# Start-up of the fox/retention trunk: input loads regrouped on the sync queue, gain columns packed with the transposed activations, and the first attention blocks reordered on all engines

A Trainium2 kernel in raw Bass, reviewed for correctness before it was run.

## The reference

~~~python
import jax, jax.numpy as jnp
from jax import lax
import numpy as np
D_MODEL = 2048
BATCH = 1
SEQ = 256
DEPTH = 2
N_MIXERS = 2
FOX_HEADS = 16
FOX_HEAD_DIM = D_MODEL // FOX_HEADS
RET_HEADS = 8
RET_QK_DIM = D_MODEL // RET_HEADS
RET_V_DIM = 2 * RET_QK_DIM
D_FF = 4 * D_MODEL
Q_BLOCK = 128
RET_CHUNK = 128
RMS_EPS = 1e-6
ROPE_BASE = 10000.0
N_FOX = (DEPTH + 1) // 2
N_RET = DEPTH // 2
kernel_name = "fox_retnet_hybrid_trunk"
def rmsnorm(x, g):
    x32 = x.astype(jnp.float32)
    y = x32 * lax.rsqrt(jnp.mean(jnp.square(x32), axis=-1, keepdims=True) + RMS_EPS)
    return (y * g.astype(jnp.float32)).astype(x.dtype)
def fox_mixer(h, wq, wk, wv, wf, bf, wo):
    B, S, _ = h.shape
    H, dh = FOX_HEADS, FOX_HEAD_DIM
    def heads(w):
        return (h @ w).reshape(B, S, H, dh).transpose(0, 2, 1, 3).astype(jnp.float32)
    q = heads(wq) * (dh ** -0.5)
    k = heads(wk)
    v = heads(wv)
    log_f = jax.nn.log_sigmoid((h @ wf + bf).astype(jnp.float32))
    c = jnp.cumsum(log_f, axis=1).transpose(0, 2, 1)
    nb = S // Q_BLOCK
    q_blocks = q.reshape(B, H, nb, Q_BLOCK, dh).transpose(2, 0, 1, 3, 4)
    c_blocks = c.reshape(B, H, nb, Q_BLOCK).transpose(2, 0, 1, 3)
    k_pos = jnp.arange(S)
    def one_block(args):
        qi, ci, bi = args
        q_pos = bi * Q_BLOCK + jnp.arange(Q_BLOCK)
        logits = jnp.einsum('bhqd,bhkd->bhqk', qi, k) + ci[..., None] - c[:, :, None, :]
        logits = jnp.where(k_pos[None, :] <= q_pos[:, None], logits, -jnp.inf)
        p = jax.nn.softmax(logits, axis=-1)
        return jnp.einsum('bhqk,bhkd->bhqd', p, v)
    o = lax.map(one_block, (q_blocks, c_blocks, jnp.arange(nb)))
    o = o.transpose(1, 0, 3, 2, 4).reshape(B, S, H * dh)
    return o.astype(h.dtype) @ wo
def rotary(x, pos):
    half = x.shape[-1] // 2
    inv = ROPE_BASE ** (-jnp.arange(half, dtype=jnp.float32) / half)
    ang = pos[:, None] * inv[None, :]
    cos, sin = jnp.cos(ang), jnp.sin(ang)
    x1, x2 = x[..., :half], x[..., half:]
    return jnp.concatenate([x1 * cos - x2 * sin, x1 * sin + x2 * cos], axis=-1)
def retention_mixer(h, wq, wk, wv, wg, gn, wo):
    B, S, _ = h.shape
    H, dk, dv, C = RET_HEADS, RET_QK_DIM, RET_V_DIM, RET_CHUNK
    pos = jnp.arange(S, dtype=jnp.float32)
    q = (h @ wq).reshape(B, S, H, dk).transpose(0, 2, 1, 3).astype(jnp.float32)
    k = (h @ wk).reshape(B, S, H, dk).transpose(0, 2, 1, 3).astype(jnp.float32)
    v = (h @ wv).reshape(B, S, H, dv).transpose(0, 2, 1, 3).astype(jnp.float32)
    q = rotary(q, pos)
    k = rotary(k, pos) * (dk ** -0.5)
    log_gamma = jnp.log1p(-jnp.exp2(-5.0 - jnp.arange(H, dtype=jnp.float32)))
    idx = jnp.arange(C, dtype=jnp.float32)
    diff = idx[:, None] - idx[None, :]
    decay_in = jnp.where(diff >= 0,
                         jnp.exp(log_gamma[:, None, None] * jnp.maximum(diff, 0.0)), 0.0)
    q_decay = jnp.exp(log_gamma[:, None] * (idx + 1.0))[:, :, None]
    k_decay = jnp.exp(log_gamma[:, None] * (C - 1.0 - idx))[:, :, None]
    chunk_decay = jnp.exp(log_gamma * C)[:, None, None]
    nc = S // C
    qc = q.reshape(B, H, nc, C, dk).transpose(2, 0, 1, 3, 4)
    kc = k.reshape(B, H, nc, C, dk).transpose(2, 0, 1, 3, 4)
    vc = v.reshape(B, H, nc, C, dv).transpose(2, 0, 1, 3, 4)
    def step(state, xs):
        qi, ki, vi = xs
        inner = jnp.einsum('bhid,bhjd->bhij', qi, ki) * decay_in
        o = (jnp.einsum('bhij,bhje->bhie', inner, vi)
             + jnp.einsum('bhid,bhde->bhie', qi * q_decay, state))
        state = chunk_decay * state + jnp.einsum('bhjd,bhje->bhde', ki * k_decay, vi)
        return state, o
    state0 = jnp.zeros((B, H, dk, dv), jnp.float32)
    _, o = lax.scan(step, state0, (qc, kc, vc))
    o = o.transpose(1, 0, 3, 2, 4).reshape(B, S, H, dv)
    o = o * lax.rsqrt(jnp.mean(jnp.square(o), axis=-1, keepdims=True) + RMS_EPS)
    o = o.reshape(B, S, H * dv) * gn.astype(jnp.float32)
    gate = jax.nn.silu((h @ wg).astype(jnp.float32))
    return (gate * o).astype(h.dtype) @ wo
def sqrelu_mlp(h, w_up, w_down):
    return jnp.square(jax.nn.relu(h @ w_up)) @ w_down
def setup_inputs(seed: int = 0) -> dict:
    key = jax.random.key(seed)
    ks = jax.random.split(key, 24)
    D = D_MODEL
    def w(k, shape, fan_in):
        return jax.random.normal(k, shape, jnp.float32) * (fan_in ** -0.5)
    def gain(k, shape):
        return 1.0 + 0.05 * jax.random.normal(k, shape, jnp.float32)
    fd = FOX_HEADS * FOX_HEAD_DIM
    rk = RET_HEADS * RET_QK_DIM
    rv = RET_HEADS * RET_V_DIM
    return {
        "x": jax.random.normal(ks[0], (BATCH, SEQ, D), jnp.float32),
        "fox_norm": gain(ks[1], (N_FOX, D)),
        "fox_wq": w(ks[2], (N_FOX, D, fd), D),
        "fox_wk": w(ks[3], (N_FOX, D, fd), D),
        "fox_wv": w(ks[4], (N_FOX, D, fd), D),
        "fox_wf": w(ks[5], (N_FOX, D, FOX_HEADS), D),
        "fox_bf": jax.random.uniform(ks[6], (N_FOX, FOX_HEADS), jnp.float32, 1.0, 5.0),
        "fox_wo": w(ks[7], (N_FOX, fd, D), fd),
        "ret_norm": gain(ks[8], (N_RET, D)),
        "ret_wq": w(ks[9], (N_RET, D, rk), D),
        "ret_wk": w(ks[10], (N_RET, D, rk), D),
        "ret_wv": w(ks[11], (N_RET, D, rv), D),
        "ret_wg": w(ks[12], (N_RET, D, rv), D),
        "ret_gn": gain(ks[13], (N_RET, rv)),
        "ret_wo": w(ks[14], (N_RET, rv, D), rv),
        "mlp_norm": gain(ks[15], (DEPTH, D)),
        "mlp_up": w(ks[16], (DEPTH, D, D_FF), D),
        "mlp_down": w(ks[17], (DEPTH, D_FF, D), D_FF),
        "final_norm": gain(ks[18], (D,)),
    }
def reference(x, fox_norm, fox_wq, fox_wk, fox_wv, fox_wf, fox_bf, fox_wo,
              ret_norm, ret_wq, ret_wk, ret_wv, ret_wg, ret_gn, ret_wo,
              mlp_norm, mlp_up, mlp_down, final_norm):
    h = x
    for layer in range(DEPTH):
        j = layer // N_MIXERS
        if layer % N_MIXERS == 0:
            h = h + fox_mixer(rmsnorm(h, fox_norm[j]), fox_wq[j], fox_wk[j], fox_wv[j],
                              fox_wf[j], fox_bf[j], fox_wo[j])
        else:
            h = h + retention_mixer(rmsnorm(h, ret_norm[j]), ret_wq[j], ret_wk[j], ret_wv[j],
                                    ret_wg[j], ret_gn[j], ret_wo[j])
        h = h + sqrelu_mlp(rmsnorm(h, mlp_norm[layer]), mlp_up[layer], mlp_down[layer])
    return rmsnorm(h, final_norm)
_drawn_inputs = setup_inputs
def setup_inputs(seed=0):
    import zlib
    import numpy as np
    out = dict(_drawn_inputs(seed))
    spreads = {}
    factors = {'ret_gn': 3.155}
    for name, (base, spread) in spreads.items():
        noise = np.random.default_rng([zlib.crc32(name.encode()), seed]).standard_normal(out[name].shape)
        drawn = base * np.exp(spread * noise) if base else spread * noise
        out[name] = __import__('jax').numpy.asarray(drawn.astype(out[name].dtype))
    for name, factor in factors.items():
        out[name] = (out[name] * factor).astype(out[name].dtype)
    return out
~~~

## The kernel before

This version passed the check below.

Parts that the change does not touch are left out, as marked.

~~~python
from contextlib import ExitStack
import concourse.bass as bass
from concourse import mybir
from concourse.alu_op_type import AluOpType as ALU
F32 = mybir.dt.float32
F32R = mybir.dt.float32r
ACT = mybir.ActivationFunctionType
AX_X = mybir.AxisListType.X
P = 128
D = 2048
S = 256
TOKS = S // P
NB = 512
KT = D // P
PER_SLOT = 2
SLOTS = KT // PER_SLOT
SW = PER_SLOT * NB
RAW = 4
QUADS = D // NB
FOX_HEADS, FOX_DIM = 16, 128
HPG = NB // FOX_DIM
GROUPS = FOX_HEADS // HPG
RET_HEADS, RET_QK, RET_V = 8, 256, 512
RET_HALF = RET_HEADS // 2
D_FF = 8192
SUPER = D_FF // D
EPS = 1e-6
MASKED = -3e38
FOX_BLOCKS = GROUPS * 3 + QUADS
MLP_BLOCKS = SUPER * 2 * QUADS
RET_BLOCKS = 2 * (RET_HALF * 3 + QUADS)
WF_COLS = KT * 2 * FOX_HEADS
BLOCKS = FOX_BLOCKS + RET_BLOCKS + 2 * MLP_BLOCKS
PAIRS = MLP_BLOCKS // 2
RING = 6
RING_AT = SLOTS - RING
RING_FIRST = (4, 0)
RAW_MLP = 6
LOADS = 2 * SLOTS
SEVEN = 7
KT_SEVEN = 4
REST = SLOTS - KT_SEVEN // PER_SLOT
# ... lines 43 to 50 left out
MLP_TILES = tiles_before(PAIRS)
MLP_USED = MLP_TILES - 2 * PAIRS
# ... lines 53 to 62 left out
    while t < 0 and i > 0:
        i -= 1
        t += tiles_of(i)
    return (i, t) if t >= 0 else None
C_ID, C_TRI, C_ONE, C_MASK = 0, P, 2 * P, 3 * P
C_COS = C_MASK + 3 * P
C_SIN = C_COS + TOKS * P
C_PICK = C_SIN + TOKS * P
C_END = C_PICK + HPG
XT_PIECES = ((0, 1), (1, 2), (2, 4), (4, 8), (8, 12), (12, 16))
WARM = 5
LO_ROW = 32
C_ROWS = LO_ROW + HPG
class Tally:
    def __init__(self, *names):
        self.base = dict.fromkeys(names, 0)
        self.off = dict.fromkeys(names, 0)
    def __call__(self, name, more=0):
        base, off = self.base[name], self.off[name] + more
        return off if isinstance(base, int) and base == 0 else base + off
    def up(self, name, by=1):
        self.off[name] += by
    def loop(self, eng, n, body, **per_round):
        before, start = dict(self.base), dict(self.off)
        with eng.Fori(0, n) as i:
            for k, d in per_round.items():
                self.base[k] = i * d + before[k]
            body(i)
        moved = {k: self.off[k] - start[k] for k in self.off if self.off[k] != start[k]}
        assert moved == per_round, (moved, per_round)
        for k, d in per_round.items():
            self.base[k] = before[k]
            self.off[k] = start[k] + n * d
def build_trunk(nc, x, x_t, w_stream, gain_t, gains, gn, wf, bf, consts, decay, out):
    with ExitStack() as ctx:
        def sb(name, cols, dt=F32, parts=P):
            return ctx.enter_context(nc.sbuf_tensor(name, [parts, cols], dt))
        def sem(name):
            return ctx.enter_context(nc.semaphore(name))
        def pair(name):
            return [sem(f"{name}{t}") for t in range(TOKS)]
        h = sb("h", TOKS * D)
        xT_hi, xT_lo = sb("xT_hi", TOKS * D, F32R), sb("xT_lo", TOKS * D, F32R)
        aT_hi, aT_lo = sb("aT_hi", TOKS * D, F32R), sb("aT_lo", TOKS * D, F32R)
        raw = sb("raw", RAW * SW)
        w_hi, w_lo = sb("w_hi", SLOTS * SW, F32R), sb("w_lo", SLOTS * SW, F32R)
        const = sb("const", C_END)
        gain = sb("gain", D)
        gain_cols = sb("gain_cols", KT)
        stage = [sb(f"stage{t}", NB) for t in range(TOKS)]
        evac = [sb(f"evac{t}", NB) for t in range(TOKS)]
        wf_split = sb("wf_split", max(WF_COLS + P - 2 * FOX_HEADS, 6 * P), F32R)
        negc = wf_split[0:C_ROWS, 0:3 * P]
        pick = wf_split[0:C_ROWS, 3 * P:3 * P + HPG]
        stat = sb("stat", 160)
        scratch = sb("scratch", 21 * 256)
        log_f_group = sb("log_f_group", TOKS * C_ROWS)
        ident = const[:, C_ID:C_ID + P]
# ... lines 121 to 140 left out
        assert at[0] <= 160
        def cut(start, n):
            return scratch[:, start:start + n]
        kT, qT = cut(0, HPG * S), cut(1024, HPG * S)
        v_fox = [cut(2048 + t * NB, NB) for t in range(TOKS)]
        probs = [cut(3072 + b * 384, 384) for b in range(2)]
        pT = cut(3840, HPG * 384)
        wf_raw = cut(0, KT * FOX_HEADS)
        gate_z, gate_a, gate_e, gate_l, gate_m = (cut(3840 + 32 * n, 32) for n in range(5))
        gate_parts = cut(4096, TOKS * 2 * FOX_HEADS)
        gate_rows = scratch[0:2 * FOX_HEADS, 4352:4352 + S]
        log_f = sb("log_f", TOKS * FOX_HEADS)
        bias_f = cut(4672, FOX_HEADS)
        xT_raw = cut(KT * FOX_HEADS, KT * S)
        qkT = cut(0, 4 * S)
        v_hi, v_lo = ([part[:, (t + 1) * D - NB:(t + 1) * D] for t in range(TOKS)] for part in (aT_hi, aT_lo))
        gate_r = [cut(2048 + t * NB, NB) for t in range(TOKS)]
        inner = cut(3072, 384)
        inner_hi, inner_lo = wf_split[:, 0:3 * P], wf_split[:, 3 * P:6 * P]
        decay_t = cut(3456, 384)
        gn_t = cut(3840, RET_V)
        rot = cut(4352, 4 * S)
        y = raw
# ... lines 164 to 174 left out
        def bank(name):
            return ctx.enter_context(nc.psum_tensor(name, [P, NB], F32))
# ... lines 177 to 181 left out
        hi_made = sem("hi_made")
        lo_made = sem("lo_made")
        w_used = sem("w_used")
        acc_done = pair("acc_done")
        acc_out = pair("acc_out")
        staged = pair("staged")
        tr_done = pair("tr_done")
        tr_hi = pair("tr_hi")
        tr_out = pair("tr_out")
        gain_cols_in = sem("gain_cols_in")
        x_in = pair("x_in")
        xT_in = [sem(f"xT_in{n}") for n in range(len(XT_PIECES))]
        xT_hi_made, xT_made = sem("xT_hi_made"), sem("xT_made")
        half_in, half_hi, half_made = sem("half_in"), sem("half_hi"), sem("half_made")
        warm_set = sem("warm_set")
        gain_in = sem("gain_in")
        ident_in, const_in = sem("ident_in"), sem("const_in")
        wf_in, bias_in = sem("wf_in"), sem("bias_in")
        zeros_set = sem("zeros_set")
# ... lines 201 to 258 left out
        def wait_sum(eng, m, i, tau):
            eng.wait_ge(sum_made, 4 * sevens(m, i) + (TAU1, TAU3, TAU2, TAU4).index(tau) + 1)
        @block.sync
        def _(sp):
            def load_slot(s):
                if s >= RAW:
                    sp.wait_ge(lo_made, s - RAW + 1)
                sp.dma_start(raw[:, s % RAW * SW:(s % RAW + 1) * SW], w_stream[0, s]).then_inc(raw_in[s % RAW], 16)
            def load_xT(piece):
                c = slice(XT_PIECES[piece][0] * S, XT_PIECES[piece][1] * S)
                sp.dma_start(xT_raw[:, c], x_t[:, c]).then_inc(xT_in[piece], 16)
            def load_x(t):
                sp.dma_start(h[:, t * D:(t + 1) * D], x[t * P:(t + 1) * P, :]).then_inc(x_in[t], 16)
            sp.dma_start(raw[:, 0:NB], w_stream[0, 0][:, 0:NB]).then_inc(half_in, 16)
            sp.dma_start(raw[:, NB:SW], w_stream[0, 0][:, NB:SW]).then_inc(raw_in[0], 16)
            load_xT(2)
            for s in range(1, RAW):
                load_slot(s)
                load_xT(s + 2)
            load_slot(4)
            load_slot(5)
            load_x(0)
            load_slot(6)
            load_slot(7)
            sp.dma_start(wf_raw, wf).then_inc(wf_in, 16)
            load_x(1)
            sp.dma_start(const[:, 0:P], consts[:, 0:P]).then_inc(ident_in, 16)
            sp.dma_start(const[:, P:C_END], consts[:, P:C_END]).then_inc(const_in, 16)
            def load_blocks(first, last, before):
                with sp.Fori(first, last) as b:
                    for s in range(SLOTS):
                        sp.wait_ge(lo_made, b * SLOTS + (s - RAW + 1 - before * SLOTS))
                        sp.dma_start(raw[:, s % RAW * SW:(s % RAW + 1) * SW],
                                     w_stream[bass.ds(b, 1), s].rearrange("o p n -> (o p) n")
                                     ).then_inc(raw_in[s % RAW], 16)
            def load_mlp(m, first, blocks):
                for i in range(PAIRS):
                    for load in range(LOADS):
                        n = i * LOADS + load
                        if n < RAW:
                            sp.wait_ge(lo_made, blocks * SLOTS - RAW + n + 1)
                        elif n >= RAW_MLP:
                            b = n - RAW_MLP
                            sp.wait_ge(mlp_lo, tile_count(m, b // LOADS, last_tile_of_load(b // LOADS, b % LOADS)))
                        block, s = block_and_slot(i, load)
                        sp.dma_start(mlp_raw(i, load), w_stream[first + 2 * i + block, s]
                                     ).then_inc(mlp_raw_in[n % RAW_MLP], 16)
            load_blocks(1, FOX_BLOCKS, 0)
            load_mlp(0, FOX_BLOCKS, FOX_BLOCKS)
            b = FOX_BLOCKS + MLP_BLOCKS
            for s in range(SLOTS):
                if s < RAW:
                    n = (PAIRS * LOADS - 1 - s) // RAW_MLP * RAW_MLP + s
                    sp.wait_ge(mlp_lo, tile_count(0, n // LOADS, last_tile_of_load(n // LOADS, n % LOADS)))
                else:
                    sp.wait_ge(lo_made, FOX_BLOCKS * SLOTS + s - RAW + 1)
                sp.dma_start(raw[:, s % RAW * SW:(s % RAW + 1) * SW], w_stream[b, s]).then_inc(raw_in[s % RAW], 16)
            load_blocks(b + 1, b + RET_BLOCKS, MLP_BLOCKS)
            load_mlp(1, b + RET_BLOCKS, FOX_BLOCKS + RET_BLOCKS)
            sp.wait_ge(scaled_dve, 1)
            sp.dma_start(out[0:P, :], y[:, 0:D]).then_inc(stored, 16)
            for n in range(QUADS):
                if n < QUADS // 2:
                    sp.wait_ge(scaled_dve, 2 + n)
                else:
                    sp.wait_ge(scaled_act, n - QUADS // 2 + 1)
                c = slice(n * NB, (n + 1) * NB)
                sp.dma_start(out[P:2 * P, c], y[:, D + n * NB:D + (n + 1) * NB]).then_inc(stored, 16)
            sp.wait_ge(stored, 16 * (1 + QUADS))
        @block.gpsimd
        def _(pool):
            pool.memset(wf_split[:, WF_COLS:].bitcast(F32), 0.0).then_inc(zeros_set, 1)
            pool.memset(log_f_group[:, :], 0.0).then_inc(zeros_set, 1)
            pool.dma_start(bias_f, bf).then_inc(bias_in, 16)
            fox_staged = QUADS
            mlp_staged = SUPER * QUADS + QUADS
            ret_staged = RET_HEADS * 2 + QUADS
            last_use = [0, fox_staged, fox_staged + mlp_staged, fox_staged + mlp_staged + ret_staged]
            def load_gain(n):
                for t in range(TOKS):
                    wait(pool, staged[t], last_use[n])
                pool.dma_start(gain[:, :], gains[n]).then_inc(gain_in, 16)
            pool.wait_ge(lo_made, SLOTS)
            load_gain(0)
            load_gain(1)
            load_gain(2)
            T = Tally("head", "block")
            T.up("block", FOX_BLOCKS)
            pool.wait_ge(mlp_lo, MLP_TILES)
            def head(i):
                wait(pool, inner_made, T("head"))
                wait(pool, gated[1], T("head"))
                pool.dma_start(decay_t, decay[bass.ds(T("head"), 1)].rearrange("o p n -> (o p) n")
                               ).then_inc(table_in, 16)
                pool.dma_start(gn_t, gn[bass.ds(T("head"), 1)].rearrange("o p n -> (o p) n")
                               ).then_inc(table_in, 16)
                pool.wait_ge(table_in, T("head") * 32 + 32)
                for t in range(TOKS):
                    pool.wait_ge(acc_out[t], T("block") + 3)
                    pool.tensor_tensor(gate_r[t], gate_r[t], gn_t, ALU.mult).then_inc(gated[t], 1)
                T.up("head")
                T.up("block", 3)
# ... lines 361 to 366 left out
        def _(pe):
            T = Tally("block", "tr0", "tr1", "staged0", "staged1", "group", "ret_head")
            def product(lhs, tok, first, last, fresh=False):
                hi_t, lo_t = lhs
                for s in range(first, last):
# ... lines 372 to 375 left out
                    if tok == 0:
                        pe.wait_ge(lo_made, T("block") * SLOTS + (s + 1))
                    for kk in range(PER_SLOT):
                        kt = s * PER_SLOT + kk
# ... lines 380 to 466 left out
            def scores(j):
# ... lines 468 to 472 left out
                if j >= 2:
                    pe.wait_ge(score_out, T("group") * HPG + (j - 1))
                ones_at_j = pick[:, j:j + 1].broadcast_to([C_ROWS, P])
                q, k = qT[:, j * S:(j + 1) * S], kT[:, j * S:(j + 1) * S]
# ... lines 477 to 479 left out
            def transpose_probs(j):
                b = mix[j % 2]
                pe.wait_ge(probs_made, T("group") * HPG + (j + 1))
                if j >= 2:
                    pe.wait_ge(pT_out, T("group") * HPG + (j - 1))
                for part in range(3):
                    m = pe.transpose(b[:, part * P:(part + 1) * P], probs[j % 2][:, part * P:(part + 1) * P], ident)
                m.then_inc(pT_done, 1)
            def mix_values(tok, blocks_ago):
                pe.wait_ge(acc_out[tok], T("block", 1 - blocks_ago))
                pe.wait_ge(pT_out, T("group") * HPG)
                wait(pe, tr_out[tok], T(f"tr{tok}"))
                for j in range(HPG):
# ... lines 493 to 530 left out
                product(xT, 1, 7, 8)
                T.up("block")
            def mix_pending():
                mix_values(1, 1)
            for s in range(SLOTS):
                both_of_slot(mix, s)
            T.up("block")
            forget_gate()
            pe.wait_ge(ident_in, 16)
            pe.wait_ge(const_in, 16)
            both_of_slot(acc, 0)
            batch(0, by_act=True, blocks_ago=1)
            both_of_slot(acc, 1)
            k_pending()
            both_of_slot(acc, 2)
            turn_gate()
            both_of_slot(acc, 3)
            product(xT, 0, 4, 8)
            product(xT, 1, 4, 6)
            q_own_and_cum()
            product(xT, 1, 6, 8)
            T.up("block")
            def group_and_k(i):
                run_block(xT, k_pending, q_own_and_cum)
                v_block()
                run_block(xT, mix_pending, k_own)
            v_block()
            run_block(xT, mix_pending, k_own)
# ... lines 559 to 562 left out
            T.loop(pe, QUADS - 1, lambda i: run_block(aT, pending, own),
                   block=1, tr0=1, tr1=1, staged0=1, staged1=1)
            def products(bank, x_hi, x_lo, slot, kk, start=False, stop=False):
                c = slot_cols(slot, kk)
                pe.matmul(bank[:, :], x_hi, w_hi[:, c], start=start, stop=False, skip_group_check=True)
                pe.matmul(bank[:, :], x_hi, w_lo[:, c], start=False, stop=False, skip_group_check=True)
                return pe.matmul(bank[:, :], x_lo, w_hi[:, c], start=False, stop=stop, skip_group_check=True)
            def x_part(lhs, tok, kt):
                c = slice(tok * D + kt * P, tok * D + (kt + 1) * P)
                return lhs[0][:, c], lhs[1][:, c]
# ... lines 573 to 577 left out
            def block_sum(m, i, t, bank, parts, start, stop):
# ... lines 579 to 581 left out
                ins.then_inc(mlp_used, 1)
            def both_tokens(m, i, t, lhs, kt, half, start=(False, False)):
                banks, dones = ((acc[0], acc[1]), (x_done, z_done)) if half == 0 else ((sc[0], sc[1]), (e_done, w_done))
                last = t == last_tile(i, half)
# ... lines 586 to 698 left out
            def first_ret_block():
# ... lines 700 to 704 left out
                pending()
                pe.wait_ge(tr_out[0], T("tr0"))
                product(xT, 0, 6, 8)
                product(xT, 1, 0, 4)
                own()
                product(xT, 1, 4, 6)
                pe.wait_ge(tr_out[1], T("tr1"))
                product(xT, 1, 6, 8)
                T.up("block")
            def ret_half(first, last):
                first()
                T.loop(pe, RET_HALF - 1, ret_head, block=3, tr0=2, tr1=2, staged0=2, staged1=2, ret_head=1)
# ... lines 717 to 728 left out
        def _(act):
            T = Tally("block", "tr0", "tr1", "squared", "group", "ret_head", "norm", "relu")
            def split(first, last, block0=False):
                for s in range(first, last):
                    use = s // RAW + 1
                    if block0:
                        act.wait_ge(raw_in[s % RAW], 16 * use)
                    else:
                        act.wait_ge(raw_in[s % RAW], T("block") * (16 * SLOTS // RAW) + 16 * (SLOTS // RAW + use))
                        if s == SLOTS - 1:
                            act.wait_ge(acc_done[1], T("block", 1))
                        else:
                            act.wait_ge(w_used, T("block") * (SLOTS - 1) + (s + 1))
                    act.activation(w_hi[:, s * SW:(s + 1) * SW], raw[:, s % RAW * SW:(s % RAW + 1) * SW],
                                   ACT.Copy).then_inc(hi_made, 1)
            def batch_hi(tok, dst, quad):
                T.up(f"tr{tok}")
                act.wait_ge(tr_done[tok], T(f"tr{tok}"))
                act.activation(dst[:, bass.ds(quad * NB + tok * D, NB)], tr[tok][:, :],
                               ACT.Copy).then_inc(tr_hi[tok], 1)
            def batch_qk(tok, dst):
                act.wait_ge(tr_done[tok], T(f"tr{tok}", 1))
                act.activation(dst.rearrange("p (j s) -> p j s", j=4)[:, :, tok * P:(tok + 1) * P],
                               tr[tok][:, :].rearrange("p (j s) -> p j s", j=4), ACT.Copy).then_inc(tr_out[tok], 1)
                T.up(f"tr{tok}")
            def acc_to(tok, dst, func, scale):
                act.wait_ge(acc_done[tok], T("block", 1))
                act.activation(dst, acc[tok][:, :], func, scale=scale).then_inc(acc_out[tok], 1)
            def square(tok, quad):
                wait(act, squared, T("squared"))
                act.activation(evac[tok][:, :], h[:, bass.ds(quad * NB + tok * D, NB)], ACT.Square,
                               accum_out=sumsq[:, bass.ds(quad + tok * QUADS, 1)]).then_inc(squared, 1)
                T.up("squared")
            def roots():
                T.up("norm")
                act.wait_ge(mean_made, T("norm"))
                act.activation(root, mean_eps, ACT.Sqrt).then_inc(root_made, 1)
            def factor(t, col):
                return col[:, t:t + 1]
            def x_hi(kt):
                piece = [n for n, (first, end) in enumerate(XT_PIECES) if first <= kt < end][0]
                act.wait_ge(xT_in[piece], 16)
                if kt == 0:
                    act.wait_ge(gain_cols_in, 16)
                act.activation(xT_hi[:, :].rearrange("p (t d) -> p t d", t=TOKS)[:, :, kt * P:(kt + 1) * P],
                               xT_raw[:, kt * S:(kt + 1) * S].rearrange("p (t d) -> p t d", t=TOKS), ACT.Copy,
                               scale=gain_cols[:, kt:kt + 1]).then_inc(xT_hi_made, 1)
            act.dma_start(xT_raw[:, 0:S], x_t[:, 0:S]).then_inc(xT_in[0], 16)
            act.dma_start(gain_cols[:, :], gain_t).then_inc(gain_cols_in, 16)
            act.dma_start(xT_raw[:, S:2 * S], x_t[:, S:2 * S]).then_inc(xT_in[1], 16)
            act.wait_ge(warm_set, 1)
            act.activation(evac[0][:, 0:1], stage[0][:, 0:1], ACT.Copy)
            act.wait_ge(half_in, 16)
            act.activation(w_hi[:, 0:NB], raw[:, 0:NB], ACT.Copy).then_inc(half_hi, 1)
            x_hi(0)
            act.wait_ge(raw_in[0], 16)
            act.activation(w_hi[:, NB:SW], raw[:, NB:SW], ACT.Copy).then_inc(hi_made, 1)
            x_hi(1)
            for s in range(1, SLOTS):
                x_hi(2 * s)
                split(s, s + 1, block0=True)
                x_hi(2 * s + 1)
                if s >= 5:
                    act.wait_ge(x_in[0], 16)
                    square(0, s - 5)
            act.wait_ge(wf_in, 16)
            act.activation(wf_split[:, 0:WF_COLS].rearrange("p (k c h) -> p k c h", k=KT, c=2)[:, :, 0, :],
                           wf_raw.rearrange("p (k h) -> p k h", k=KT), ACT.Copy).then_inc(wf_hi_made, 1)
            square(0, 3)
            act.wait_ge(x_in[1], 16)
            for n in range(QUADS):
                split(n, n + 1)
                square(1, n)
            roots()
            def proj(scale, dst):
                acc_to(0, stage[0][:, :], ACT.Copy, factor(0, scale))
                split(0, 2)
                batch_qk(0, dst)
                split(2, 6)
                acc_to(1, stage[1][:, :], ACT.Copy, factor(1, scale))
                split(6, 8)
                T.up("block")
                batch_qk(1, dst)
            def exponentials(j):
                act.wait_ge(score_out, T("group") * HPG + (j + 1))
                b, p = 2 * (j % 2), probs[j % 2]
                act.activation(p[:, 0:P], p[:, 0:P], ACT.Exp, bias=row_max[:, b:b + 1],
                               accum_out=row_sum[:, b:b + 1])
                act.activation(p[:, P:3 * P], p[:, P:3 * P], ACT.Exp, bias=row_max[:, b + 1:b + 2],
                               accum_out=row_sum[:, b + 1:b + 2]).then_inc(exp_made, 1)
            def probs_T(j):
                act.wait_ge(pT_done, T("group") * HPG + (j + 1))
                act.activation(pT[:, j * 384:(j + 1) * 384], mix[j % 2][:, 0:384], ACT.Copy).then_inc(pT_out, 1)
            def q_and_v(g):
                proj(rstd_q, qT)
                exponentials(0)
                exponentials(1)
                probs_T(0)
                acc_to(0, v_fox[0], ACT.Copy, factor(0, rstd))
                exponentials(2)
                probs_T(1)
                exponentials(3)
                split(0, 1)
                probs_T(2)
                split(1, 3)
                probs_T(3)
                split(3, 4)
                batch_hi(0, aT_hi, g)
                split(4, 7)
                acc_to(1, v_fox[1], ACT.Copy, factor(1, rstd))
                split(7, 8)
                T.up("block")
                T.up("group")
                batch_hi(1, aT_hi, g)
            def group_and_k(g):
                q_and_v(g)
                proj(rstd, kT)
            act.wait_ge(norm_made, 1)
            for t in range(TOKS):
                act.wait_ge(acc_done[t], 1)
                act.activation(stage[t][:, :], mix[t][:, :], ACT.Copy, scale=factor(t, rstd)).then_inc(acc_out[t], 1)
            split(4, 5)
            batch_qk(0, kT)
            split(5, 7)
            batch_qk(1, kT)
            split(7, 8)
            T.up("block")
            act.wait_ge(gate_zed, 1)
            act.activation(gate_e, gate_a, ACT.Exp, scale=-1.0).then_inc(gate_exp, 1)
            act.wait_ge(gate_exp, 1)
            act.activation(gate_l, gate_e, ACT.Ln, bias=1.0).then_inc(gate_ln, 1)
            T.loop(act, GROUPS - 1, group_and_k, block=3, tr0=3, tr1=3, group=1)
            q_and_v(GROUPS - 1)
            def add_block(n, normed=False, batches=False, feeds=True):
                if normed:
                    act.wait_ge(acc_out[0], T("block", 1))
                    square(0, n)
                if feeds:
                    split(0, 2)
                if batches:
                    batch_hi(0, xT_hi, n)
# ... lines 870 to 879 left out
            def adds_before_mlp():
                add_block(0, normed=True, batches=True)
                act.activation(full1, tr[1][:, :], ACT.Copy).then_inc(full_out, 1)
                T.loop(act, QUADS - 2, lambda n: add_block(n + 1, normed=True, batches=True),
                       block=1, tr0=1, tr1=1, squared=2)
            def hi(m, i, t):
# ... lines 886 to 897 left out
                act.activation(w_hi[:, slot * SW:(slot + 1) * SW], mlp_raw(i, load_of(i, t)),
                               ACT.Copy).then_inc(mlp_hi, 1)
            def s_high(m, count, up):
                act.wait_ge(s_made, m * (SUPER + 1) + count)
                act.activation(w_hi[:, s_cols(up)], s_full, ACT.Copy).then_inc(s_hi, 1)
            def squared_relu(tok, done, bank, out, count):
                act.wait_ge(done, count)
                act.activation(evac[tok][:, :], bank[:, :], ACT.Relu).then_inc(out, 1)
                act.wait_ge(out, count)
                act.activation(stage[tok][:, :], evac[tok][:, :], ACT.Square).then_inc(staged[tok], 1)
            def squared_relu_of_sum(tok, out, count):
                act.wait_ge(out, count)
                T.up("relu")
                act.activation(evac[tok][:, :], evac[tok][:, :], ACT.Relu).then_inc(relu_made, 1)
                act.wait_ge(relu_made, T("relu"))
                act.activation(stage[tok][:, :], evac[tok][:, :], ACT.Square).then_inc(staged[tok], 1)
            def square_of_h(tok, quad, out, count):
                act.wait_ge(out, count)
# ... lines 916 to 1099 left out
        def _(dve):
            T = Tally("block", "hi0", "hi1", "step", "norm", "mixer_norm", "group", "ret_head", "full", "folded")
            def step(ins):
                ins.then_inc(dve_step, 1)
                T.up("step")
                dve.wait_ge(dve_step, T("step"))
            def split(first, last, block0=False):
                for s in range(first, last):
                    dve.wait_ge(hi_made, s + 1 if block0 else T("block") * SLOTS + (SLOTS + s + 1))
                    c = slice(s * SW, (s + 1) * SW)
                    dve.tensor_tensor(w_lo[:, c], raw[:, s % RAW * SW:(s % RAW + 1) * SW],
                                      w_hi[:, c].bitcast(F32), ALU.subtract).then_inc(lo_made, 1)
            def batch_lo(tok, dst_hi, dst_lo, quad):
                T.up(f"hi{tok}")
# ... lines 1114 to 1126 left out
            def norm_for_mixer():
# ... lines 1128 to 1130 left out
                step(dve.reciprocal(rstd, root))
                dve.tensor_scalar(rstd_q, rstd, FOX_DIM ** -0.5, None, ALU.mult).then_inc(norm_made, 1)
            def norm_for_mlp():
                mean_squares()
                step(dve.reciprocal(inv_ms, mean_eps))
            def x_lo(kt):
                dve.wait_ge(xT_hi_made, kt + 1)
                in_toks = lambda part: part.rearrange("p (t d) -> p t d", t=TOKS)
                hi_cols, lo_cols = (in_toks(x[:, :])[:, :, kt * P:(kt + 1) * P] for x in (xT_hi, xT_lo))
                dve.scalar_tensor_tensor(lo_cols, in_toks(xT_raw[:, kt * S:(kt + 1) * S]), gain_cols[:, kt:kt + 1],
                                         hi_cols.bitcast(F32), ALU.mult, ALU.subtract).then_inc(xT_made, 1)
            dve.memset(stage[0][:, 0:S], 0.0).then_inc(warm_set, 1)
            dve.wait_ge(half_hi, 1)
            dve.tensor_tensor(w_lo[:, 0:NB], raw[:, 0:NB], w_hi[:, 0:NB].bitcast(F32),
                              ALU.subtract).then_inc(half_made, 1)
            x_lo(0)
            dve.wait_ge(hi_made, 1)
            dve.tensor_tensor(w_lo[:, NB:SW], raw[:, NB:SW], w_hi[:, NB:SW].bitcast(F32),
                              ALU.subtract).then_inc(lo_made, 1)
            x_lo(1)
            for s in range(1, SLOTS):
                x_lo(2 * s)
                split(s, s + 1, block0=True)
                x_lo(2 * s + 1)
            dve.wait_ge(wf_hi_made, 1)
            wf_hi, wf_lo = (wf_split[:, 0:WF_COLS].rearrange("p (k c h) -> p k c h", k=KT, c=2)[:, :, c, :]
                            for c in range(2))
            dve.tensor_tensor(wf_lo, wf_raw.rearrange("p (k h) -> p k h", k=KT), wf_hi.bitcast(F32),
                              ALU.subtract).then_inc(wf_made, 1)
            split(0, 4)
            norm_for_mixer()
            def masked(j):
                head = T("group") * HPG
                b, p, s_bank = 2 * (j % 2), probs[j % 2], sc[j % 2]
                dve.wait_ge(score_done, head + (j + 1))
                if j >= 2:
                    dve.wait_ge(pT_done, head + (j - 1))
                dve.scalar_tensor_tensor(p[:, 0:P], s_bank[:, 0:P], c_group[:, j:j + 1], mask[:, 0:P],
                                         ALU.add, ALU.add)
                step(dve.scalar_tensor_tensor(p[:, P:3 * P], s_bank[:, P:3 * P], c_group[:, HPG + j:HPG + j + 1],
                                              mask[:, P:3 * P], ALU.add, ALU.add))
# ... lines 1172 to 1174 left out
            def normalised(j):
                b, p = 2 * (j % 2), probs[j % 2]
                dve.wait_ge(exp_made, T("group") * HPG + (j + 1))
                step(dve.reciprocal(row_inv[:, b:b + 2], row_sum[:, b:b + 2]))
                dve.tensor_scalar(p[:, 0:P], p[:, 0:P], row_inv[:, b:b + 1], None, ALU.mult)
# ... lines 1180 to 1184 left out
            def gate_rows_out():
                dve.wait_ge(gate_done, 1)
                dve.tensor_copy(gate_rows, sc[1][0:2 * FOX_HEADS, 0:S]).then_inc(gate_out, 1)
            def log_sigmoid():
                dve.wait_ge(gate_turned, 1)
                dve.wait_ge(bias_in, 16)
                dve.wait_ge(norm_made, 1)
                step(dve.tensor_copy(gate_parts, sc[0][:, 0:TOKS * 2 * FOX_HEADS]))
# ... lines 1193 to 1202 left out
                step(dve.tensor_tensor(log_f[:, :], gate_m, gate_l, ALU.subtract))
            def q_and_v(g):
                f_group = log_f_group[:, :].rearrange("p (t r) -> p t r", t=TOKS)
                f = log_f[:, :].rearrange("p (t h) -> p t h", t=TOKS)[:, :, bass.ds(g * HPG, HPG)]
                dve.tensor_copy(f_group[:, :, 0:HPG], f)
                dve.tensor_copy(f_group[:, :, LO_ROW:C_ROWS], f).then_inc(cum_src, 1)
                split(0, 4)
                dve.wait_ge(cum_done, T("group", 1))
                dve.tensor_copy(c_group, sc[0][:, 0:TOKS * HPG])
                dve.tensor_scalar(negc[:, P:3 * P], sc[0][0:C_ROWS, P:3 * P], -1.0, None, ALU.mult)
# ... lines 1213 to 1216 left out
                dve.scalar_tensor_tensor(negc[low, 0:P], sc[0][low, P:2 * P], -1.0, negc[low, 0:P].bitcast(F32),
                                         ALU.mult, ALU.subtract).then_inc(cum_out, 1)
                dve.wait_ge(cum_out, T("group", 1))
                split(4, 8)
                T.up("block")
# ... lines 1222 to 1613 left out
def kernel(x, fox_norm, fox_wq, fox_wk, fox_wv, fox_wf, fox_bf, fox_wo, ret_norm, ret_wq, ret_wk, ret_wv,
           ret_wg, ret_gn, ret_wo, mlp_norm, mlp_up, mlp_down, final_norm):
    import numpy as np
    import concourse.bacc as bacc
    from concourse.bass_utils import run_bass_kernel_spmd
    a = np.asarray
    rows = lambda v: np.broadcast_to(a(v)[..., None, :], a(v).shape[:-1] + (P, a(v).shape[-1]))
    table, decay = shape_constants()
    arrays = {
        "x": np.ascontiguousarray(a(x)[0]),
        "x_t": np.ascontiguousarray(a(x)[0].T.reshape(KT, P, S).transpose(1, 0, 2).reshape(P, KT * S)),
        "w_stream": weight_stream(
            a(fox_wk)[0], a(fox_wq)[0], a(fox_wv)[0], a(fox_wo)[0], a(ret_wq)[0], a(ret_wk)[0], a(ret_wv)[0],
            a(ret_wg)[0], a(ret_wo)[0], a(mlp_up), a(mlp_down)),
        "gain_t": np.ascontiguousarray(a(fox_norm)[0].reshape(KT, P).T),
        "gains": np.ascontiguousarray(np.stack([
            rows(mlp_norm)[0], rows(ret_norm)[0], rows(mlp_norm)[1], rows(final_norm)])),
        "gn": np.ascontiguousarray(rows(a(ret_gn)[0].reshape(RET_HEADS, RET_V))),
        "wf": np.ascontiguousarray(a(fox_wf)[0].reshape(KT, P, FOX_HEADS).transpose(1, 0, 2).reshape(P, -1)),
        "bf": np.ascontiguousarray(rows(fox_bf)[0]),
        "consts": table,
        "decay": decay,
    }
    nc = bacc.Bacc("TRN2", target_bir_lowering=False, num_devices=1)
    ins = [nc.dram_tensor(f"in_{n}", v.shape, F32, kind="ExternalInput").ap() for n, v in arrays.items()]
    out = nc.dram_tensor("out", (S, D), F32, kind="ExternalOutput").ap()
# ... lines 1640 to 1643 left out
~~~

## The change

The change shortens the head of the kernel. The fox gain columns travel in the same DMA as the first two transposed x tiles, so one transfer on the sync queue replaces three on the ScalarE queue. The bias and identity tables are loaded later, in between the weights of block 1, which is unrolled on SP for that purpose, and the other constant tables right after those weights. ScalarE, VectorE and TensorE run the x split, the norm and the first weight splits in a new order. The first q projection is peeled out of ScalarE's group loop so that weight splits can run ahead of the accumulator evacuation.

~~~diff
--- before.py
+++ after.py
@@ -68,9 +68,9 @@
 C_COS = C_MASK + 3 * P
 C_SIN = C_COS + TOKS * P
 C_PICK = C_SIN + TOKS * P
 C_END = C_PICK + HPG
-XT_PIECES = ((0, 1), (1, 2), (2, 4), (4, 8), (8, 12), (12, 16))
+XT_PIECES = ((0, 2), (2, 4), (4, 8), (8, 12), (12, 16))
 WARM = 5
 LO_ROW = 32
 C_ROWS = LO_ROW + HPG
 class Tally:
@@ -92,9 +92,9 @@
         assert moved == per_round, (moved, per_round)
         for k, d in per_round.items():
             self.base[k] = before[k]
             self.off[k] = start[k] + n * d
-def build_trunk(nc, x, x_t, w_stream, gain_t, gains, gn, wf, bf, consts, decay, out):
+def build_trunk(nc, x, x_t, w_stream, gains, gn, wf, bf, consts, decay, out):
     with ExitStack() as ctx:
         def sb(name, cols, dt=F32, parts=P):
             return ctx.enter_context(nc.sbuf_tensor(name, [parts, cols], dt))
         def sem(name):
@@ -107,9 +107,8 @@
         raw = sb("raw", RAW * SW)
         w_hi, w_lo = sb("w_hi", SLOTS * SW, F32R), sb("w_lo", SLOTS * SW, F32R)
         const = sb("const", C_END)
         gain = sb("gain", D)
-        gain_cols = sb("gain_cols", KT)
         stage = [sb(f"stage{t}", NB) for t in range(TOKS)]
         evac = [sb(f"evac{t}", NB) for t in range(TOKS)]
         wf_split = sb("wf_split", max(WF_COLS + P - 2 * FOX_HEADS, 6 * P), F32R)
         negc = wf_split[0:C_ROWS, 0:3 * P]
@@ -150,9 +149,10 @@
         gate_parts = cut(4096, TOKS * 2 * FOX_HEADS)
         gate_rows = scratch[0:2 * FOX_HEADS, 4352:4352 + S]
         log_f = sb("log_f", TOKS * FOX_HEADS)
         bias_f = cut(4672, FOX_HEADS)
-        xT_raw = cut(KT * FOX_HEADS, KT * S)
+        gain_cols = cut(KT * FOX_HEADS, KT)
+        xT_raw = cut(KT * FOX_HEADS + KT, KT * S)
         qkT = cut(0, 4 * S)
         v_hi, v_lo = ([part[:, (t + 1) * D - NB:(t + 1) * D] for t in range(TOKS)] for part in (aT_hi, aT_lo))
         gate_r = [cut(2048 + t * NB, NB) for t in range(TOKS)]
         inner = cut(3072, 384)
@@ -187,9 +187,8 @@
         staged = pair("staged")
         tr_done = pair("tr_done")
         tr_hi = pair("tr_hi")
         tr_out = pair("tr_out")
-        gain_cols_in = sem("gain_cols_in")
         x_in = pair("x_in")
         xT_in = [sem(f"xT_in{n}") for n in range(len(XT_PIECES))]
         xT_hi_made, xT_made = sem("xT_hi_made"), sem("xT_made")
         half_in, half_hi, half_made = sem("half_in"), sem("half_hi"), sem("half_made")
@@ -264,26 +263,35 @@
                 if s >= RAW:
                     sp.wait_ge(lo_made, s - RAW + 1)
                 sp.dma_start(raw[:, s % RAW * SW:(s % RAW + 1) * SW], w_stream[0, s]).then_inc(raw_in[s % RAW], 16)
             def load_xT(piece):
-                c = slice(XT_PIECES[piece][0] * S, XT_PIECES[piece][1] * S)
-                sp.dma_start(xT_raw[:, c], x_t[:, c]).then_inc(xT_in[piece], 16)
+                first, end = XT_PIECES[piece]
+                c = slice(KT + first * S if piece else 0, KT + end * S)
+                at = KT * FOX_HEADS
+                sp.dma_start(scratch[:, at + c.start:at + c.stop], x_t[:, c]).then_inc(xT_in[piece], 16)
             def load_x(t):
                 sp.dma_start(h[:, t * D:(t + 1) * D], x[t * P:(t + 1) * P, :]).then_inc(x_in[t], 16)
+            load_xT(0)
             sp.dma_start(raw[:, 0:NB], w_stream[0, 0][:, 0:NB]).then_inc(half_in, 16)
             sp.dma_start(raw[:, NB:SW], w_stream[0, 0][:, NB:SW]).then_inc(raw_in[0], 16)
-            load_xT(2)
+            load_xT(1)
             for s in range(1, RAW):
                 load_slot(s)
-                load_xT(s + 2)
+                load_xT(s + 1)
             load_slot(4)
             load_slot(5)
             load_x(0)
             load_slot(6)
             load_slot(7)
+            load_x(1)
             sp.dma_start(wf_raw, wf).then_inc(wf_in, 16)
-            load_x(1)
-            sp.dma_start(const[:, 0:P], consts[:, 0:P]).then_inc(ident_in, 16)
+            for s in range(SLOTS):
+                sp.wait_ge(lo_made, SLOTS + s - RAW + 1)
+                sp.dma_start(raw[:, s % RAW * SW:(s % RAW + 1) * SW], w_stream[1, s]).then_inc(raw_in[s % RAW], 16)
+                if s == 0:
+                    sp.dma_start(bias_f, bf).then_inc(bias_in, 16)
+                if s == 1:
+                    sp.dma_start(const[:, 0:P], consts[:, 0:P]).then_inc(ident_in, 16)
             sp.dma_start(const[:, P:C_END], consts[:, P:C_END]).then_inc(const_in, 16)
             def load_blocks(first, last, before):
                 with sp.Fori(first, last) as b:
                     for s in range(SLOTS):
@@ -302,9 +310,9 @@
                             sp.wait_ge(mlp_lo, tile_count(m, b // LOADS, last_tile_of_load(b // LOADS, b % LOADS)))
                         block, s = block_and_slot(i, load)
                         sp.dma_start(mlp_raw(i, load), w_stream[first + 2 * i + block, s]
                                      ).then_inc(mlp_raw_in[n % RAW_MLP], 16)
-            load_blocks(1, FOX_BLOCKS, 0)
+            load_blocks(2, FOX_BLOCKS, 0)
             load_mlp(0, FOX_BLOCKS, FOX_BLOCKS)
             b = FOX_BLOCKS + MLP_BLOCKS
             for s in range(SLOTS):
                 if s < RAW:
@@ -328,9 +336,8 @@
         @block.gpsimd
         def _(pool):
             pool.memset(wf_split[:, WF_COLS:].bitcast(F32), 0.0).then_inc(zeros_set, 1)
             pool.memset(log_f_group[:, :], 0.0).then_inc(zeros_set, 1)
-            pool.dma_start(bias_f, bf).then_inc(bias_in, 16)
             fox_staged = QUADS
             mlp_staged = SUPER * QUADS + QUADS
             ret_staged = RET_HEADS * 2 + QUADS
             last_use = [0, fox_staged, fox_staged + mlp_staged, fox_staged + mlp_staged + ret_staged]
@@ -536,17 +543,17 @@
                 both_of_slot(mix, s)
             T.up("block")
             forget_gate()
             pe.wait_ge(ident_in, 16)
-            pe.wait_ge(const_in, 16)
             both_of_slot(acc, 0)
+            both_of_slot(acc, 1)
             batch(0, by_act=True, blocks_ago=1)
-            both_of_slot(acc, 1)
+            both_of_slot(acc, 2)
             k_pending()
-            both_of_slot(acc, 2)
             turn_gate()
             both_of_slot(acc, 3)
             product(xT, 0, 4, 8)
+            pe.wait_ge(const_in, 16)
             product(xT, 1, 4, 6)
             q_own_and_cum()
             product(xT, 1, 6, 8)
             T.up("block")
@@ -767,24 +774,19 @@
                 return col[:, t:t + 1]
             def x_hi(kt):
                 piece = [n for n, (first, end) in enumerate(XT_PIECES) if first <= kt < end][0]
                 act.wait_ge(xT_in[piece], 16)
-                if kt == 0:
-                    act.wait_ge(gain_cols_in, 16)
                 act.activation(xT_hi[:, :].rearrange("p (t d) -> p t d", t=TOKS)[:, :, kt * P:(kt + 1) * P],
                                xT_raw[:, kt * S:(kt + 1) * S].rearrange("p (t d) -> p t d", t=TOKS), ACT.Copy,
                                scale=gain_cols[:, kt:kt + 1]).then_inc(xT_hi_made, 1)
-            act.dma_start(xT_raw[:, 0:S], x_t[:, 0:S]).then_inc(xT_in[0], 16)
-            act.dma_start(gain_cols[:, :], gain_t).then_inc(gain_cols_in, 16)
-            act.dma_start(xT_raw[:, S:2 * S], x_t[:, S:2 * S]).then_inc(xT_in[1], 16)
             act.wait_ge(warm_set, 1)
             act.activation(evac[0][:, 0:1], stage[0][:, 0:1], ACT.Copy)
+            x_hi(0)
             act.wait_ge(half_in, 16)
             act.activation(w_hi[:, 0:NB], raw[:, 0:NB], ACT.Copy).then_inc(half_hi, 1)
-            x_hi(0)
+            x_hi(1)
             act.wait_ge(raw_in[0], 16)
             act.activation(w_hi[:, NB:SW], raw[:, NB:SW], ACT.Copy).then_inc(hi_made, 1)
-            x_hi(1)
             for s in range(1, SLOTS):
                 x_hi(2 * s)
                 split(s, s + 1, block0=True)
                 x_hi(2 * s + 1)
@@ -795,12 +797,16 @@
             act.activation(wf_split[:, 0:WF_COLS].rearrange("p (k c h) -> p k c h", k=KT, c=2)[:, :, 0, :],
                            wf_raw.rearrange("p (k h) -> p k h", k=KT), ACT.Copy).then_inc(wf_hi_made, 1)
             square(0, 3)
             act.wait_ge(x_in[1], 16)
-            for n in range(QUADS):
-                split(n, n + 1)
-                square(1, n)
+            split(0, 1)
+            square(1, 0)
+            square(1, 1)
+            split(1, 2)
+            square(1, 2)
+            square(1, 3)
             roots()
+            split(2, 4)
             def proj(scale, dst):
                 acc_to(0, stage[0][:, :], ACT.Copy, factor(0, scale))
                 split(0, 2)
                 batch_qk(0, dst)
@@ -818,10 +824,9 @@
                                accum_out=row_sum[:, b + 1:b + 2]).then_inc(exp_made, 1)
             def probs_T(j):
                 act.wait_ge(pT_done, T("group") * HPG + (j + 1))
                 act.activation(pT[:, j * 384:(j + 1) * 384], mix[j % 2][:, 0:384], ACT.Copy).then_inc(pT_out, 1)
-            def q_and_v(g):
-                proj(rstd_q, qT)
+            def attend(g):
                 exponentials(0)
                 exponentials(1)
                 probs_T(0)
                 acc_to(0, v_fox[0], ACT.Copy, factor(0, rstd))
@@ -839,8 +844,11 @@
                 split(7, 8)
                 T.up("block")
                 T.up("group")
                 batch_hi(1, aT_hi, g)
+            def q_and_v(g):
+                proj(rstd_q, qT)
+                attend(g)
             def group_and_k(g):
                 q_and_v(g)
                 proj(rstd, kT)
             act.wait_ge(norm_made, 1)
@@ -856,9 +864,19 @@
             act.wait_ge(gate_zed, 1)
             act.activation(gate_e, gate_a, ACT.Exp, scale=-1.0).then_inc(gate_exp, 1)
             act.wait_ge(gate_exp, 1)
             act.activation(gate_l, gate_e, ACT.Ln, bias=1.0).then_inc(gate_ln, 1)
-            T.loop(act, GROUPS - 1, group_and_k, block=3, tr0=3, tr1=3, group=1)
+            split(0, 4)
+            acc_to(0, stage[0][:, :], ACT.Copy, factor(0, rstd_q))
+            batch_qk(0, qT)
+            split(4, 6)
+            acc_to(1, stage[1][:, :], ACT.Copy, factor(1, rstd_q))
+            split(6, 8)
+            T.up("block")
+            batch_qk(1, qT)
+            attend(0)
+            proj(rstd, kT)
+            T.loop(act, GROUPS - 2, group_and_k, block=3, tr0=3, tr1=3, group=1)
             q_and_v(GROUPS - 1)
             def add_block(n, normed=False, batches=False, feeds=True):
                 if normed:
                     act.wait_ge(acc_out[0], T("block", 1))
@@ -1139,16 +1157,16 @@
                 hi_cols, lo_cols = (in_toks(x[:, :])[:, :, kt * P:(kt + 1) * P] for x in (xT_hi, xT_lo))
                 dve.scalar_tensor_tensor(lo_cols, in_toks(xT_raw[:, kt * S:(kt + 1) * S]), gain_cols[:, kt:kt + 1],
                                          hi_cols.bitcast(F32), ALU.mult, ALU.subtract).then_inc(xT_made, 1)
             dve.memset(stage[0][:, 0:S], 0.0).then_inc(warm_set, 1)
+            x_lo(0)
             dve.wait_ge(half_hi, 1)
             dve.tensor_tensor(w_lo[:, 0:NB], raw[:, 0:NB], w_hi[:, 0:NB].bitcast(F32),
                               ALU.subtract).then_inc(half_made, 1)
-            x_lo(0)
+            x_lo(1)
             dve.wait_ge(hi_made, 1)
             dve.tensor_tensor(w_lo[:, NB:SW], raw[:, NB:SW], w_hi[:, NB:SW].bitcast(F32),
                               ALU.subtract).then_inc(lo_made, 1)
-            x_lo(1)
             for s in range(1, SLOTS):
                 x_lo(2 * s)
                 split(s, s + 1, block0=True)
                 x_lo(2 * s + 1)
@@ -1156,10 +1174,11 @@
             wf_hi, wf_lo = (wf_split[:, 0:WF_COLS].rearrange("p (k c h) -> p k c h", k=KT, c=2)[:, :, c, :]
                             for c in range(2))
             dve.tensor_tensor(wf_lo, wf_raw.rearrange("p (k h) -> p k h", k=KT), wf_hi.bitcast(F32),
                               ALU.subtract).then_inc(wf_made, 1)
-            split(0, 4)
+            split(0, 2)
             norm_for_mixer()
+            split(2, 4)
             def masked(j):
                 head = T("group") * HPG
                 b, p, s_bank = 2 * (j % 2), probs[j % 2], sc[j % 2]
                 dve.wait_ge(score_done, head + (j + 1))
@@ -1620,13 +1639,13 @@
     rows = lambda v: np.broadcast_to(a(v)[..., None, :], a(v).shape[:-1] + (P, a(v).shape[-1]))
     table, decay = shape_constants()
     arrays = {
         "x": np.ascontiguousarray(a(x)[0]),
-        "x_t": np.ascontiguousarray(a(x)[0].T.reshape(KT, P, S).transpose(1, 0, 2).reshape(P, KT * S)),
+        "x_t": np.concatenate([a(fox_norm)[0].reshape(KT, P).T,
+                               a(x)[0].T.reshape(KT, P, S).transpose(1, 0, 2).reshape(P, KT * S)], axis=1),
         "w_stream": weight_stream(
             a(fox_wk)[0], a(fox_wq)[0], a(fox_wv)[0], a(fox_wo)[0], a(ret_wq)[0], a(ret_wk)[0], a(ret_wv)[0],
             a(ret_wg)[0], a(ret_wo)[0], a(mlp_up), a(mlp_down)),
-        "gain_t": np.ascontiguousarray(a(fox_norm)[0].reshape(KT, P).T),
         "gains": np.ascontiguousarray(np.stack([
             rows(mlp_norm)[0], rows(ret_norm)[0], rows(mlp_norm)[1], rows(final_norm)])),
         "gn": np.ascontiguousarray(rows(a(ret_gn)[0].reshape(RET_HEADS, RET_V))),
         "wf": np.ascontiguousarray(a(fox_wf)[0].reshape(KT, P, FOX_HEADS).transpose(1, 0, 2).reshape(P, -1)),
~~~

## The check

The check is the build for the chip, then a run in the instruction-level simulator with its race detector on. The run must end, and the outputs must be finite and agree with the reference within bounds. The ways it can end:

A. it passes
B. a data race: two accesses to the same memory (SBUF, PSUM or DRAM) that nothing orders, a PSUM bank conflict among them
C. a semaphore race: a wait that different increments can meet, or an increment or clear that is not ordered with a wait and can change what the wait sees
D. deadlock or hang: instructions wait on each other for ever, whether the build finds the cycle, the simulator stops, or the run times out
E. NaN or inf turns up in an output or on the way
F. wrong values: finite, but they differ from the reference by more than the check allows
G. a read of memory that was never written or still holds another tile's data, or an access out of bounds
H. the build refuses the kernel: no space, an operand or instruction that the hardware rules do not allow, or a check of the builder such as low-precision accumulation
I. the chip stops the program with an error

## The review, before the run

**Packed x_t and scratch layout.** `gain_cols` is scratch 256..271 and `xT_raw` is 272..4367. Piece 0 copies `x_t[:, 0:528]` to scratch 256..783. Piece 1 starts at column 528, landing at 784, so the indices agree. ACT waits for `xT_in[0]` before the first use of the gains, and DVE follows through `xT_hi_made`. The concatenated array has the gains first, and the argument order matches `build_trunk`.

`xT_raw` now overlaps `gate_rows` (4352..4607) by 16 columns. `gate_rows` is written after `gate_done`, by which time block 0 has consumed every `xT_made`. `kT` overwrites `gain_cols` only after `tr_done[0]`, which is later still. Both are safe.

**SP waits.** Unrolled block 1 waits for `SLOTS + s - RAW + 1` = 5..12, the values the loop gave for b = 1. `load_blocks(2, ...)` continues at 13. The pieces are issued as 0, 1, then 2..4, which covers all five.

**Norm against splits.** DVE `split(0, 2)` needs `hi_made` 10, which ACT reaches before `roots()`. ACT `split(2, 4)` comes after `roots()`, and DVE's after the norm. There is no cycle. There are still eight squares.

**PE order.** `ident_in` needs only `lo_made` 6 and `const_in` only 12; neither depends on a later PE step. The peeled ACT `split(0, 4)` waits for `w_used` 8..11, which slots 0..3 of block 1 deliver. `acc_to(0)` waits for `acc_done[0]` = 2, and `batch_qk(0, qT)` for `tr_done[0]` = 2. PE meets all of these without needing a later ACT step.

**const_in.** The PE wait now comes after `turn_gate()`. `pick` lies in `wf_split`, and its writer is not shown. If DVE copies it from `const` and relied on `gate_turned` for ordering, that order is gone. The shown lines cannot settle this.

**ACT group loop: the least trusted place.** Previously `T.loop(act, GROUPS - 1, group_and_k, ...)` ran g = 0, 1, 2 and `q_and_v(GROUPS - 1)` ran g = 3. Now `attend(0)` is peeled and the loop is `T.loop(act, GROUPS - 2, group_and_k, ...)`. `Tally.loop` opens `eng.Fori(0, n)` and calls `body(i)`, so the body receives g = 0 and 1, not 1 and 2. `group_and_k` is not shifted, whereas `adds_before_mlp` passes `n + 1` after its own peeled block.

The semaphore counts do not suffer. `T("group")`, `T("block")` and the transpose tallies carry the peeled trip in `off`, so every wait has the right value and the `moved == per_round` assertion holds.

The address does suffer: `g` reaches `batch_hi(0, aT_hi, g)` and `batch_hi(1, aT_hi, g)`, which write `dst[:, bass.ds(quad * NB + tok * D, NB)]`. For token 0:

- Group 0 writes columns 0..511, correctly.
- Group 1 (i = 0) writes 0..511 again, where 512..1023 was due.
- Group 2 (i = 1) writes 512..1023, where 1024..1535 was due.
- Group 3 writes 1536..2047, correctly.

Columns 1024..1535, and 3072..3583 for token 1, are never written by ACT during fox attention.

DVE's group loop is untouched by the diff. Its `batch_lo(tok, dst_hi, dst_lo, quad)` forms the low part from `tr` minus the high part of the same quad, after `tr_hi`. In group 1 it therefore reads `aT_hi` columns 512..1023, which nothing has written yet: the pool memsets cover only `wf_split` and `log_f_group`, and no earlier phase uses `aT_hi`. The simulator supplies NaN, so the subtraction puts NaN into `aT_lo`. The output projection would then spread it through `h`.

The handshakes `tr_done`, `tr_hi` and `tr_out` still order these accesses, so this is neither a race nor a hang. On a chip with stale finite SBUF it would be plain wrong values. The missing cure is a shifted index such as `lambda g: group_and_k(g + 1)`.

The cause is a read of never-written SBUF; the visible symptom is NaN on the way, so the choice lies between E and G.

A 3%, B 8%, C 1%, D 3%, E 46%, F 6%, G 31%, H 1%, I 1%.

Forecast: E.

## The result

The version read memory that it had not written, or went out of bounds.

~~~text
RuntimeError: Attempt to read data for sbuf tensor aT_hi (id: 9) accessed memory that's uninitialized
~~~

## The repair

A later version passed the same check. Against the failing version:

~~~diff
--- before.py
+++ after.py
@@ -869,19 +869,19 @@
             acc_to(0, stage[0][:, :], ACT.Copy, factor(0, rstd_q))
             batch_qk(0, qT)
             split(4, 6)
             acc_to(1, stage[1][:, :], ACT.Copy, factor(1, rstd_q))
             split(6, 8)
             T.up("block")
             batch_qk(1, qT)
             attend(0)
             proj(rstd, kT)
-            T.loop(act, GROUPS - 2, group_and_k, block=3, tr0=3, tr1=3, group=1)
+            T.loop(act, GROUPS - 2, lambda g: group_and_k(g + 1), block=3, tr0=3, tr1=3, group=1)
             q_and_v(GROUPS - 1)
             def add_block(n, normed=False, batches=False, feeds=True):
                 if normed:
                     act.wait_ge(acc_out[0], T("block", 1))
                     square(0, n)
                 if feeds:
                     split(0, 2)
                 if batches:
                     batch_hi(0, xT_hi, n)
~~~

## Why

**The fault.** The diff peels the first trip out of ScalarE's group loop but leaves the loop index unshifted:

`attend(0)`
`proj(rstd, kT)`
`T.loop(act, GROUPS - 2, group_and_k, block=3, tr0=3, tr1=3, group=1)`
`q_and_v(GROUPS - 1)`

`GROUPS` is 16 / 4 = 4. `Tally.loop` opens `with eng.Fori(0, n) as i:` and calls `body(i)`, so with n = 2 the body gets g = 0 and g = 1. The two groups still to do are 1 and 2. Before the change the loop ran `GROUPS - 1` = 3 trips with g = 0, 1, 2, and `q_and_v(GROUPS - 1)` did group 3.

**Where g matters.** On ScalarE, g is used only in `batch_hi(0, aT_hi, g)` and `batch_hi(1, aT_hi, g)`. They write `dst[:, bass.ds(quad * NB + tok * D, NB)]`, with `NB` = 512 and `D` = 2048.

| Group | g passed | Token 0 columns written | Columns due |
|---|---|---|---|
| 0, peeled | 0 | 0..511 | 0..511 |
| 1, i = 0 | 0 | 0..511 | 512..1023 |
| 2, i = 1 | 1 | 512..1023 | 1024..1535 |
| 3, after the loop | 3 | 1536..2047 | 1536..2047 |

Token 1 is the same, shifted by 2048. Columns 1024..1535 and 3072..3583 are not written by ScalarE in this phase. Columns 512..1023 are written one group late.

**Why nothing else objects.** `T("group")`, `T("block")` and the transpose tallies carry the peeled trip in `off`, so every wait value is right. `assert moved == per_round` checks the tallies and cannot see a column index.

**How the message arises.** The diff leaves VectorE's group loop alone. Judging by its signature, `batch_lo(tok, dst_hi, dst_lo, quad)` appears to form the low part from the high part of the same quad. In group 1 it would read `aT_hi` columns 512..1023 before anything had filled them, which fits `Attempt to read data for sbuf tensor aT_hi (id: 9) accessed memory that's uninitialized`.

**The repair.** One line changes: the body becomes `lambda g: group_and_k(g + 1)`. The trips then pass g = 1 and 2, and quads 0 to 3 are each written once, in the group that owns them. This cures the fault, because it corrects the address and adds no memset or wait. `adds_before_mlp` already had this form with `lambda n: add_block(n + 1, normed=True, batches=True)`.

The rest of the change stayed as it was and passed with this line: the packed `x_t`, the unrolled block 1 on SP, the moved `const_in` wait, and the reordered norm and splits. None of it caused the failure.

**Not settled.** The message names neither the engine nor the columns. The body of `batch_lo` and VectorE's group loop are among the lines left out. A later read of quad 2 by TensorE's output projection would also be uninitialized, though it comes after all groups.

## On a chip

Yes: by the code, group 1's high part replaces group 0's, quad 2 of `aT_hi` keeps whatever SBUF held, and, if `batch_lo` is as inferred, the low parts of groups 1 and 2 are formed against the wrong bytes, so the output projection gets wrong operands. The wait values stay right, so nothing in the code points to a hang; wrong numbers without an error are expected, not run on a chip.

## The review in hindsight

The review named the cause exactly. It expanded `Fori(0, n)` to g = 0 and 1, followed `g` into `batch_hi`, listed the unwritten columns and gave the repair that was later used. It nevertheless forecast E, with G at 31%.

The step that went wrong is "The simulator supplies NaN, so the subtraction puts NaN into `aT_lo`." It assumed without support that the read would go through and that the failure would show in its result. Its own later conclusion, "The cause is a read of never-written SBUF", matches case G. The read also comes before any value it could spoil, so in a question of what fails first the read should have ranked above the NaN. The tool stopped at the read.

Its doubt about `const_in` and `pick` was fairly marked as open. The passing version keeps that order.

## What to carry to other kernels

When a trip is peeled off the front of a loop whose index starts at zero, list the index of every trip, including the peeled ones, and follow it into each address. Counters that carry an offset across the peel can keep every semaphore wait right while the address is one trip behind, so matching counts do not clear such a change. Compare the peeled engine's index with that of an engine whose loop was left alone. In this run the simulator stopped at the read of a never-written slice; a slice that holds older data may give no such message.
